# Two modulated layers: long convolution, neighbourhood and differential attention, gated merge, FFN

A Trainium2 kernel in raw Bass, and a series of changes to it. Each change is traced through the code, then its result is given.

Each engine has its own instruction stream, and each stream covers two layers. SP streams weight strips and modulation strips from DRAM. GPSIMD splits each weight strip into a high and a low part, and PE forms three products per weight tile into PSUM. ACT copies PSUM out and applies the table functions, while DVE does the elementwise work, the maxima and the low halves of the split operands. SBUF buffers are placed by hand with `keep` and `at`, and many `at` buffers share bytes across phases. Counting semaphores order the engines against each other, and DVE drains order some accesses inside DVE.

## The inputs

The reference program's inputs, by name, type and shape:

~~~text
x_prompt: float32 [1, 128, 1024]
x_sample: float32 [1, 512, 1024]
cache_na_k: float32 [1, 2, 128, 8, 64]
cache_na_v: float32 [1, 2, 128, 8, 64]
cache_da_k: float32 [1, 2, 128, 8, 64]
cache_da_v: float32 [1, 2, 128, 8, 64]
c: float32 [1, 1024]
c_ctx: float32 [1024]
w_ada: float32 [2, 1024, 6144]
b_ada: float32 [2, 6144]
norm_mix: float32 [2, 1024]
norm_ffn: float32 [2, 1024]
w_in: float32 [2, 1024, 7680]
hy_conv_w: float32 [2, 3, 1536]
hy_conv_b: float32 [2, 1536]
hy_filt_w1: float32 [2, 33, 64]
hy_filt_b1: float32 [2, 64]
hy_filt_w2: float32 [2, 64, 64]
hy_filt_b2: float32 [2, 64]
hy_filt_w3: float32 [2, 64, 2048]
hy_filt_freq: float32 [2, 64]
hy_bias: float32 [2, 2, 512]
na_rpb: float32 [2, 8, 15, 31]
da_lambda: float32 [2, 4, 32]
da_subln: float32 [2, 64]
w_lift: float32 [2, 3, 512, 1024]
w_out: float32 [2, 1024, 1024]
w_ffn_in: float32 [2, 1024, 5632]
w_ffn_out: float32 [2, 2816, 1024]
norm_final: float32 [1024]
~~~

## The kernel

This version passes the check below. Parts that the changes do not touch are left out, as marked.

~~~python
import math
from contextlib import ExitStack
import numpy as np
import concourse.bass as bass
from concourse import mybir
F32 = mybir.dt.float32
F32R = mybir.dt.float32r
BF16 = mybir.dt.bfloat16
ALU = mybir.AluOpType
ACT = mybir.ActivationFunctionType
AX = mybir.AxisListType.X
DEPTH = 2
D = 1024
KD = D // 128
C = 128
L = 512
T = C + L
HALF = T // 2
NT = T // 128
BW = 512
KB = BW // 128
HEADS = 8
GW = 64
ROWS = L // GW
BLK = 16
DFF = 2816
KF = DFF // 128
KFH = KF // 2
FEAT = 33
HID = 64
EPS = 1e-6
NEG = -1e30
DA_SCALE = 32 ** -0.5
TW = T + 2
LAT0 = C + 1
N_UHY, N_NA, N_DA, N_MERGE, N_OUT = 12, 12, 12, 36, 8
N_FIN, N_FOUT = 2 * KFH, KFH
S_UHY = 0
S_NA = S_UHY + N_UHY
S_DA = S_NA + N_NA
S_MERGE = S_DA + N_DA
S_OUT = S_MERGE + N_MERGE
S_FFN = S_OUT + N_OUT
STRIPS = S_FFN + 2 * (N_FIN + N_FOUT)
N_ADA = 6 * KD
ADA_SLOTS = 3
NA_BLOCKS = [[0, 1], [0, 1, 2], [1, 2, 3], [2, 3]]
NA_BIAS0 = [2, 1, 1, 0]
MASK0 = [0, 2, 5, 8]
P_BADA, P_NMIX, P_NFFN, P_CW, P_CB, P_HB, P_END = 0, 48, 56, 64, 100, 112, 120
R_SUB, R_LAM, R_LI, R_END = 0, 64, 192, 194
W_LA, W_LB, W_CA, W_CB, W_EPS, W_M0, W_END = 0, 1, 2, 3, 4, 5, 7
def build(nc, a):
    ctx = ExitStack()
    with ctx:
        def sem(name):
            return ctx.enter_context(nc.semaphore(name))
        top = [-(-nc.sbuf_base // 32) * 32]
        def keep(name, shape, dt):
            size = int(np.prod(shape[1:])) * (2 if dt == BF16 else 4)
            t = nc.alloc_sbuf_tensor_at(name, list(shape), dt, offset=top[0])
            top[0] += -(-size // 32) * 32
            return t
# ... lines 64 to 81 left out
        amod = keep("amod", [128, 2, KD, 2], F32)
        linv = keep("linv", [128, 16], F32)
        mx = keep("mx", [128, 4], F32)
        nmx = keep("nmx", [128, 4], F32)
        sums = keep("sums", [128, 2, 40], F32)
        rsum = keep("rsum", [128, 2, 40], F32)
        coef = keep("coef", [128, 4], F32)
        lamt = keep("lamt", [128, 72], F32)
        ssq = keep("ssq", [128, 40], F32)
        base = top[0]
        def at(name, kib, shape, dt=F32):
            size = int(np.prod(shape[1:])) * (2 if dt == BF16 else 4)
            off = base + int(round(kib * 1024))
            assert off % 4 == 0 and off + size <= nc.sbuf_usable_end, (name, off + size)
            return nc.alloc_sbuf_tensor_at(name, list(shape), dt, offset=off)
# ... lines 97 to 142 left out
        NRPB = 7 * 31 + 48
        rpbr = at("rpbr", 131.5, [128, HEADS, NRPB])
        nap = [at(f"nap{i}", 140 + 2 * i, [128, 512]) for i in range(2)]
        napt = [at(f"napt{i}", 144 + 2 * i, [128, 4, 128]) for i in range(2)]
        nkout = at("nkout", 148, [128, BW])
        daq = at("daq", 71, [128, KB, T])
        dak = at("dak", 81, [128, KB, T])
        yda_hi = at("yda_hi", 71, [128, KB, T], F32R)
        yda_lo = at("yda_lo", 81, [128, KB, T], F32R)
        dav = at("dav", 91, [128, NT, BW])
        dao = at("dao", 111.5, [128, NT, BW])
        dckt = at("dckt", 121.5, [128, BW])
        dcv = at("dcv", 123.5, [128, BW])
        dckz = at("dckz", 125.5, [128, 2, KB, 128])
        dkz = at("dkz", 129.5, [128, 2, KB, 128])
        dp1 = [at(f"dp1{i}", 133.5 + 5 * i, [128, 640]) for i in range(2)]
        dp2 = [at(f"dp2{i}", 136 + 5 * i, [128, 640]) for i in range(2)]
        dpt = [at(f"dpt{i}", 143.5 + 2.5 * i, [128, 5, 128]) for i in range(2)]
        dsw = at("dsw", 143.5, [128, L])
        draw = [at(f"draw{i}", 133.5 + 2.5 * i, [128, T]) for i in range(2)]
        dkout = at("dkout", 148.5, [128, BW])
        dosq = at("dosq", 125.5, [128, NT, BW])
        mghi = at("mghi", 111.5, [128, KD, T], F32R)
        mglo = at("mglo", 131.5, [128, KD, T], F32R)
        sig = [at(f"sig{i}", 91 + 2.5 * i, [128, T]) for i in range(2)]
        macc = [at(f"macc{i}", 96 + 2.5 * i, [128, T]) for i in range(2)]
        ahi = at("ahi", 57.5, [128, KFH, T], F32R)
        alo = at("alo", 86, [128, KFH, T], F32R)
# ... lines 171 to 174 left out
        PS = ctx.enter_context(nc.psum_tensor("PS", [128, 8, 512], F32))
        PSF = PS[:, :, :].rearrange("p b n -> p (b n)")
        spectra = nc.dram_tensor("spectra", [2, NT, 128, 3, BW], F32, kind="Internal").ap()
        def pair(p):
            return PS[:, 2 * p:2 * p + 2, 0:HALF]
        def halves(ap):
            return ap.rearrange("p (h n) -> p h n", h=2)
# ... lines 182 to 251 left out
        s_drope = sem("da_rope")
        s_dv = sem("da_v_sum")
        s_dve = sem("da_v_kept")
        s_dcache = sem("da_cache_in")
        s_dct = sem("da_turned")
        s_dce = sem("da_turn_kept")
        s_dkz = sem("da_own_keys")
        s_lamv = sem("lambda_dots")
        s_lame = sem("lambda_exp")
        s_ds = sem("da_scores")
        s_dm = sem("da_max")
        s_dp = sem("da_probs")
        s_da = sem("da_diff")
# ... lines 265 to 295 left out
        def end_layer(eng, lay, clears=False):
            eng.drain().then_inc(s_layer_end, 1)
            if clears:
                eng.wait_ge(s_layer_end, 3)
                eng.sem_clear(layer_sems)
                eng.sem_inc(s_cleared, 1)
            eng.wait_ge(s_cleared, lay + 1)
        block = ctx.enter_context(nc.Block())
        def grid(ap):
            return ap.rearrange("p (r b c) -> p b r c", r=ROWS, b=4)
        def rows_of(ap):
            return ap.rearrange("p (r c) -> p r c", c=BLK)
        def blocks_of(ap):
            return ap.rearrange("p (b r c) -> p b r c", b=4, c=BLK)
        @block.sync
        def _(sp):
            for dst, src in ((xin[:, :, :], a["x_in"]), (ident[:, :], a["ident"]), (cin[:, :, :], a["cond"]),
                             (identb[:, :], a["identb"]), (ones[:, :], a["ones"]), (maskb[:, :, :], a["maskb"]),
                             (ropec[:, :], a["ropec"]), (ropes[:, :], a["ropes"]), (wcol[:, :], a["wcol"]),
                             (nfin[:, :], a["nfin"])):
                sp.dma_start(dst, src).then_inc(s_const, 16)
            with sp.Fori(0, DEPTH) as lay:
                with sp.Fori(0, N_ADA // ADA_SLOTS) as i:
                    for j in range(ADA_SLOTS):
                        n = lay * N_ADA + i * ADA_SLOTS + j
                        sp.wait_ge(s_merged_free, lay + 1)
                        sp.sem_inc(s_ada_turn, 1)
                        sp.wait_ge(ada_used, n + 1)
                        sp.dma_start(ada[j][:, :, :].rearrange("p k n -> p (k n)"),
                                     a["w_ada"][n]).then_inc(ada_in[j], 16)
                with sp.Fori(0, STRIPS // 2) as i:
                    for j in range(2):
                        n = lay * STRIPS + i * 2 + j
                        sp.wait_ge(w_split, n + 1)
                        sp.dma_start(wraw[j][:, :, :].rearrange("p k n -> p (k n)"),
                                     a["w_strips"][n]).then_inc(w_in[j], 16)
        @block.gpsimd
        def _(pool):
            pool.sem_inc(w_split, 2)
            with pool.Fori(0, DEPTH * STRIPS // 2) as i:
                for j in range(2):
                    pool.wait_ge(w_in[j], 16 * (i + 1))
                    pool.wait_ge(w_used, 2 * i + j + 1)
                    pool.sem_inc(s_turn, 1)
                    raw, hi, lo = (w[j][:, :, :].rearrange("p k n -> p (k n)") for w in (wraw, whi, wlo))
                    nc.gpsimd.tensor_scalar(hi, raw, 1.0, None, ALU.mult)
                    pool.drain()
                    nc.gpsimd.tensor_tensor(lo, raw, hi, ALU.subtract).then_inc(w_split, 1)
        @block.tensor
        def _(pe):
            pe.sem_inc(w_used, 2)
            pe.sem_inc(ada_used, ADA_SLOTS)
            pe.sem_inc(s_merged_free, 1)
            def tiles_of(lay, idx, slot, work):
                pe.wait_ge(w_split, lay * STRIPS + idx + 3)
                for t, (kt, hi, lo, p, start, stop, done) in enumerate(work):
                    out = pair(p)
                    for m, (w, mv) in enumerate(((whi, hi), (whi, lo), (wlo, hi))):
                        for h in range(2):
                            ins = pe.matmul(out[:, h, :], w[slot][:, kt, :], mv[:, h * HALF:(h + 1) * HALF],
                                            start=start and m == 0, stop=stop and m == 2)
                    if done is not None:
                        ins.then_inc(done, 1)
                pe.drain().then_inc(w_used, 1) if done is not None else ins.then_inc(w_used, 1)
            def h_work(p, done, n=KD):
                return [(k, hhi[:, k, :], hlo[:, k, :], p, k == 0, k == KD - 1,
                         done if k == KD - 1 else None) for k in range(KD)]
# ... lines 363 to 378 left out
            def norm_sums(waits):
                for k in range(KD):
                    pe.wait_ge(s_sq, waits + k + 1)
                    for h in range(2):
                        ins = pe.matmul(PS[:, h, 0:HALF], ones[:, :], sq[k % 2][:, h * HALF:(h + 1) * HALF],
                                        start=(k == 0), stop=(k == KD - 1))
                    ins.then_inc(s_ss, 1)
# ... lines 386 to 396 left out
            with pe.Fori(0, DEPTH) as lay:
# ... lines 398 to 400 left out
                def ada_strips(n):
                    for _ in range(n):
                        m = ada_n[0]
                        if m == N_ADA:
                            return
                        ada_n[0] += 1
                        j = m % ADA_SLOTS
                        pe.wait_ge(ada_in[j], 16 * (lay * (N_ADA // ADA_SLOTS) + m // ADA_SLOTS + 1))
                        for k in range(KD):
                            ins = pe.matmul(PS[:, 7, 2 * m:2 * m + 2], ada[j][:, k, :], cs[:, k, :],
                                            start=(k == 0), stop=(k == KD - 1))
                        ins.then_inc(ada_used, 1)
# ... lines 413 to 425 left out
                for n in range(4 * NT):
# ... lines 427 to 429 left out
                    pe.matmul(PS[:, n % 4, :], farg[:, i * 128:(i + 1) * 128], fw3[:, q, :],
                              start=True, stop=True).then_inc(s_hmm, 1)
                    if n % 2:
                        ada_strips(1)
# ... lines 434 to 489 left out
                    def forward(s, fc):
                        if s >= 2:
                            pe.wait_ge(s_y, 5 * o + s - 1)
                        for part, (lt, ct) in enumerate(((ctab, cctab), (stab, cstab))):
                            out = PS[:, 2 * (s % 2) + part, :]
                            if fc == 0:
                                ins = pe.matmul(out, ct[:, :], zt[:, 0, :], start=True, stop=True)
                            else:
                                for r in range(4):
                                    ins = pe.matmul(out, lt[:, r, (fc - 1) * 128:fc * 128], zt[:, 1 + r, :],
                                                    start=(r == 0), stop=(r == 3))
                        ins.then_inc(s_z, 1)
# ... lines 502 to 536 left out
                def na_scores(n):
# ... lines 538 to 543 left out
                    if qb == 0:
                        pe.matmul(out[:, 0:128], q, nak[r0:r0 + 64, ch, 0:C],
                                  start=True, stop=True).then_inc(s_ns, 1)
                        return
                    j = qb - 1
# ... lines 549 to 554 left out
                    pe.matmul(out[:, cache0:cache0 + 128], q, nckT[r0:r0 + 64, ch, :],
                              start=True, stop=True).then_inc(s_ns, 1)
                def na_turn(n):
                    qb = n // HEADS
                    nk = 1 if qb == 0 else len(NA_BLOCKS[qb - 1]) + 1
                    pe.wait_ge(s_np, n + 1)
                    if n >= 2:
                        pe.wait_ge(s_npt, n - 1)
                    for i in range(nk):
                        ins = pe.transpose(PS[:, 2 + n % 2, i * 128:(i + 1) * 128],
                                           nap[n % 2][:, i * 128:(i + 1) * 128], ident[:, :])
                    ins.then_inc(s_nt, 1)
# ... lines 567 to 607 left out
                pe.wait_ge(s_drope, 8)
                for c in range(KB):
                    ins = pe.transpose(PS[:, 7, c * 128:(c + 1) * 128], dak[:, c, 0:C], ident[:, :])
                ins.then_inc(s_dct, 1)
                pe.wait_ge(s_dve, 5)
                pe.wait_ge(s_dce, 2)
                pe.wait_ge(s_dkz, 1)
                def da_scores(n):
                    qb, h = n // HEADS, n % HEADS
                    if n >= 2:
                        pe.wait_ge(s_dp, n - 1)
                        pe.wait_ge(s_dpt, n - 1)
                    b = 3 * (n % 2)
                    for m in range(2):
                        f0 = h * 64 + m * 32
                        r0, ch = f0 % 128, f0 // 128
                        q = daq[r0:r0 + 32, ch, qb * 128:(qb + 1) * 128]
                        r1 = r0 - 32 * m
                        own = (dkz if qb == 0 else dckz)[r1:r1 + 64, m, ch, :]
                        if qb:
                            pe.matmul(PS[:, b + 2 * m, :], q, dak[r0:r0 + 32, ch, C:T], start=True, stop=True)
                        ins = pe.matmul(PS[:, b + 1, 384 * m:384 * m + 128],
                                        daq[r1:r1 + 64, ch, qb * 128:(qb + 1) * 128], own, start=True, stop=True)
                    ins.then_inc(s_ds, 1)
                def da_turn(n):
                    qb = n // HEADS
                    pe.wait_ge(s_da, n + 1)
                    if n >= 1:
                        pe.wait_ge(s_dpt, n)
                    if qb:
                        for i in range(4):
                            pe.transpose(PS[:, 6, i * 128:(i + 1) * 128], dp1[n % 2][:, i * 128:(i + 1) * 128],
                                         ident[:, :])
                    pe.transpose(PS[:, 3 * (n % 2) + 1, 128:256], dp1[n % 2][:, 512:640],
                                 ident[:, :]).then_inc(s_dt, 1)
                def da_pv(n):
                    qb, h = n // HEADS, n % HEADS
                    pe.wait_ge(s_dpt, n + 1)
                    if h == 0 and qb >= 1:
                        pe.wait_ge(s_do, qb)
                    hc = slice(h * 64, (h + 1) * 64)
                    vs = [(4, dav[:, 0, hc])] if qb == 0 else \
                        [(i, dav[:, 1 + i, hc]) for i in range(4)] + [(4, dcv[:, hc])]
                    for r, (i, v) in enumerate(vs):
                        ins = pe.matmul(PS[:, 7, hc], dpt[n % 2][:, i, :], v, start=(r == 0), stop=(r == len(vs) - 1))
                    ins.then_inc(s_dpv, 1)
                da_scores(0)
                for n in range(40):
                    if n + 1 < 40:
                        da_scores(n + 1)
                    da_turn(n)
                    if n >= 1:
                        da_pv(n - 1)
                da_pv(39)
                pe.wait_ge(s_don, 1)
                for qb in range(NT):
                    if qb >= 2:
                        pe.wait_ge(s_yda, qb - 1)
                    for c in range(KB):
                        ins = pe.transpose(PS[:, qb % 2, c * 128:(c + 1) * 128],
# ... lines 668 to 671 left out
                with pe.Fori(0, 2) as i:
                    for mp in range(2):
                        for b in range(3):
                            g = i * 12 + mp * 6 + b * 2
                            s0 = S_MERGE + i * 18 + mp * 9 + b * 3
                            sl = (mp * 9 + b * 3) % 2
                            pe.wait_ge(s_lused, g + 2)
                            tiles_of(lay, s0, sl, [
                                (4 * m + k, ys[b][0][:, k, :], ys[b][1][:, k, :], m, k == 0, k == KB - 1,
                                 s_lift if k == KB - 1 else None) for m in range(2) for k in range(KB)])
                            for m in range(2):
                                pe.wait_ge(s_sig, g + m + 1)
                                tiles_of(lay, s0 + 1 + m, (sl + 1 + m) % 2, h_work(2 + m, s_gate))
                pe.wait_ge(s_mg, 8)
                pe.wait_ge(s_sig, 26)
                for m in range(KD):
                    if m >= 4:
                        pe.wait_ge(s_x, m - 3)
                    tiles_of(lay, S_OUT + m, m % 2, [
                        (k, mghi[:, k, :], mglo[:, k, :], m % 4, k == 0, k == KD - 1,
                         s_o if k == KD - 1 else None) for k in range(KD)])
                pe.wait_ge(s_x, 8)
                norm_sums(8)
# ... lines 695 to 700 left out
                    def ffn_in(i, j, slot):
                        pe.wait_ge(s_gact, f * KFH + i * 2 + j + 1)
                        for u in range(2):
                            tiles_of(lay, s0 + (i * 2 + j) * 2 + u, (slot + u) % 2,
                                     h_work(2 * j + u, s_fi if u else None))
# ... lines 706 to 733 left out
        def _(act):
            A = nc.scalar.activation
            def norm_squares(waits, xwait):
                for k in range(KD):
                    if xwait is not None:
                        act.wait_ge(xwait[0], xwait[1] + k + 1)
                    if k >= 2:
                        act.wait_ge(s_ss, waits + k - 1)
                    A(sq[k % 2][:, :], x[:, k, :], ACT.Square).then_inc(s_sq, 1)
            def norm_root(waits):
                act.wait_ge(s_ss, waits + KD)
                A(halves(rstd[:, :]), PS[:, 0:2, 0:HALF], ACT.Sqrt, bias=wcol[:, W_EPS:W_EPS + 1],
                  scale=1.0 / D).then_inc(s_rt, 1)
            def norm_apply(waits, which):
                shift = 24 * which
                for k in range(KD):
                    act.wait_ge(s_t, waits + k + 1)
                    if k >= 2:
                        act.wait_ge(s_h, waits + k - 1)
                    for sgm, cols in enumerate((slice(0, C), slice(C, T))):
                        A(hf[k % 2][:, cols], tn[k % 2][:, cols], ACT.Identity,
                          bias=mod[:, shift + k, sgm:sgm + 1], scale=amod[:, which, k, sgm:sgm + 1])
                    act.drain()
                    A(hhi[:, k, :], hf[k % 2][:, :], ACT.Copy).then_inc(s_hi, 1)
            act.wait_ge(s_const, 160)
            A(csig[:, :, :], cin[:, :, :], ACT.Sigmoid).then_inc(s_csig, 1)
            act.wait_ge(s_xev, 2 * NT)
            with act.Fori(0, DEPTH) as lay:
# ... lines 762 to 799 left out
                act.wait_ge(s_l1, 1)
                norm_squares(0, None)
                norm_root(0)
                act.wait_ge(s_modr, 1)
                norm_apply(0, 0)
                for b in range(2):
                    act.wait_ge(s_spout[b], 16 * 5)
                for b in range(2):
                    for col in (0, LAT0, LAT0 + 1 + L):
                        nc.scalar.activation(rawu[b][:, col:col + 1], ones[:, 0:1], ACT.Copy, scale=0.0)
                act.wait_ge(s_h, 8)
                for n in range(12):
                    act.wait_ge(s_u, n + 1)
                    if n >= 2:
                        act.wait_ge(s_uconv, n - 1)
                    r = rawu[n % 2]
                    g = grid(r[:, LAT0 + 1:LAT0 + 1 + L])
                    p0, p1 = PS[:, 2 * (n % 4), :], PS[:, 2 * (n % 4) + 1, :]
                    A(r[:, 1:1 + C], p0[:, 0:C], ACT.Copy)
                    A(g[:, 0], rows_of(p0[:, C:C + 128]), ACT.Copy)
                    A(g[:, 1, 0:4], rows_of(p0[:, C + 128:HALF]), ACT.Copy)
                    A(g[:, 1, 4:8], rows_of(p1[:, 0:64]), ACT.Copy)
                    A(g[:, 2:4], p1[:, 64:HALF].rearrange("p (b r c) -> p b r c", b=2, c=BLK),
                      ACT.Copy).then_inc(s_uraw, 1)
                for o in range(2):
                    def load_spectrum(s):
                        fc = FC_ORDER[s]
                        parts = 3 if fc < 2 else 2
                        u = 5 * o + s
                        if u >= 2:
                            act.wait_ge(s_y, u - 1)
                        act.dma_start(hld[u % 2][:, 0:parts, :], spectra[o, fc, :, 0:parts, :]).then_inc(
                            s_hld[u % 2], 16)
                    load_spectrum(0)
                    load_spectrum(1)
                    for i in range(NT):
                        act.wait_ge(s_ztm, 5 * o + i + 1)
                        A(zt[:, i, :], PS[:, i % 4, :], ACT.Copy).then_inc(s_zt, 1)
                    for s in range(2, NT):
                        load_spectrum(s)
                    for c in range(KB):
# ... lines 841 to 844 left out
                        A(ztmp[c % 2][:, 0:T + 1], uhy[:, c, 0:T + 1], ACT.Copy,
                          scale=par[:, P_HB + 4 * o + c:P_HB + 4 * o + c + 1]).then_inc(s_zb, 1)
                        if o == 1:
                            act.wait_ge(s_zn, 4 * o + c + 1)
                            if c == 0:
                                act.wait_ge(s_z, 10)
                            A(yhy_hi[:, c, 0:C], ztmp[c % 2][:, 0:C], ACT.Copy)
                            A(blocks_of(yhy_hi[:, c, C:T]), grid(ztmp[c % 2][:, LAT0:LAT0 + L]), ACT.Copy).then_inc(s_yhi, 1)
                act.wait_ge(s_yhy, 4)
                act.dma_start(nckt[:, :], a["cache_na_k"][lay]).then_inc(s_ncache, 16)
                act.dma_start(ncv[:, :], a["cache_na_v"][lay]).then_inc(s_ncache, 16)
                act.dma_start(rpbr[:, :, :], a["rpb"][lay]).then_inc(s_ncache, 16)
                for n in range(8):
                    act.wait_ge(s_nq, n + 1)
                    dst, sc = (naq, 0.125) if n < 4 else (nak, 1.0)
                    A(halves(dst[:, n % 4, :]), pair(n % 4), ACT.Copy, scale=sc).then_inc(s_nqe, 1)
                act.wait_ge(s_nv, 1)
                for i in range(NT):
                    A(nav[:, i, :], PS[:, i, :], ACT.Copy).then_inc(s_nve, 1)
                act.wait_ge(s_nve, 1)
                act.dma_start(a["new_na_v"][lay], nav[:, 0, :]).then_inc(s_ko, 16)
                act.wait_ge(s_nct, 1)
                A(nckT[:, :, :].rearrange("p c n -> p (c n)"), PS[:, 6, :], ACT.Copy).then_inc(s_nce, 1)
                act.wait_ge(s_nct, 2)
                A(nkout[:, :], PS[:, 7, :], ACT.Copy).then_inc(s_nce, 1)
                act.wait_ge(s_nce, 2)
                act.dma_start(a["new_na_k"][lay], nkout[:, :]).then_inc(s_ko, 16)
                for n in range(40):
# ... lines 873 to 878 left out
                    A(nap[n % 2][:, 0:nk], src, ACT.Exp, bias=nmx[:, n % 2:n % 2 + 1], scale=1.0,
                      accum_out=sums[:, 0, n:n + 1]).then_inc(s_np, 1)
                for qb in range(NT):
                    act.wait_ge(s_noT, qb + 1)
                    src = PS[:, 6 + qb % 2, :]
                    A(yna_hi[:, :, qb * 128:(qb + 1) * 128], src.rearrange("p (c n) -> p c n", c=KB),
                      ACT.Copy).then_inc(s_nyhi, 1)
                act.wait_ge(s_yna, 5)
                act.wait_ge(s_ko, 16 * 2)
# ... lines 888 to 891 left out
                for n in range(8):
                    act.wait_ge(s_dq, n + 1)
                    if n >= 2:
                        act.wait_ge(s_drope, n - 1)
                    A(halves(draw[n % 2][:, :]), pair(n % 4), ACT.Copy).then_inc(s_dqe, 1)
                act.wait_ge(s_dv, 1)
                for i in range(NT):
                    A(dav[:, i, :], PS[:, i, :], ACT.Copy).then_inc(s_dve, 1)
                act.wait_ge(s_dve, 1)
                act.dma_start(a["new_da_v"][lay], dav[:, 0, :]).then_inc(s_ko, 16)
                act.wait_ge(s_dct, 1)
                for m in range(2):
                    ins = A(dckz[:, m].rearrange("p c n -> p (c n)"), PS[:, 6, :], ACT.Copy,
                            scale=wcol[:, W_M0 + m:W_M0 + m + 1])
                ins.then_inc(s_dce, 1)
                act.wait_ge(s_dct, 2)
                A(dkout[:, :], PS[:, 7, :], ACT.Copy).then_inc(s_dce, 1)
                act.wait_ge(s_dce, 2)
                act.dma_start(a["new_da_k"][lay], dkout[:, :]).then_inc(s_ko, 16)
                def da_exp(n):
                    qb, b = n // HEADS, 3 * (n % 2)
# ... lines 913 to 921 left out
                    A(dp2[n % 2][:, 0:hi2], s2, ACT.Exp, bias=nmx[:, q + 1:q + 2], scale=DA_SCALE,
                      accum_out=sums[:, 1, n:n + 1]).then_inc(s_dp, 1)
                def da_keep(n):
                    qb = n // HEADS
                    act.wait_ge(s_dt, n + 1)
                    if n >= 2:
                        act.wait_ge(s_dpv, n - 1)
                    if qb:
                        A(dpt[n % 2][:, 0:4, :].rearrange("p i n -> p (i n)"), PS[:, 6, :], ACT.Copy)
                    A(dpt[n % 2][:, 4, :], PS[:, 3 * (n % 2) + 1, 128:256], ACT.Copy).then_inc(s_dpt, 1)
                for n in range(40):
                    da_exp(n)
# ... lines 934 to 937 left out
                A(ssq[:, :], ssq[:, :], ACT.Sqrt, bias=wcol[:, W_EPS:W_EPS + 1],
                  scale=1.0 / 64).then_inc(s_dsr, 1)
                for qb in range(NT):
                    act.wait_ge(s_doT, qb + 1)
                    A(yda_hi[:, :, qb * 128:(qb + 1) * 128], PS[:, qb % 2, :].rearrange("p (c n) -> p c n", c=KB),
                      ACT.Copy).then_inc(s_dyhi, 1)
                act.wait_ge(s_ko, 16 * 4)
                with act.Fori(0, 4) as i:
                    for b in range(3):
                        for m in range(2):
                            g = i * 6 + b * 2 + m
                            act.wait_ge(s_gate, g + 1)
                            act.wait_ge(s_lused, g + 1)
                            A(halves(sig[m][:, :]), pair(2 + m), ACT.Sigmoid).then_inc(s_sig, 1)
                    for m in range(2):
                        act.wait_ge(s_macc, i * 2 + m + 1)
                        A(mghi[:, 2 * i + m, :], macc[m][:, :], ACT.Copy).then_inc(s_mhi, 1)
                norm_squares(8, (s_x, 0))
                norm_root(8)
                norm_apply(8, 1)
                for f in range(2):
                    if f:
                        act.wait_ge(s_xf, 8)
                    def ffn_act(i, j):
                        c = f * KFH + i * 2 + j
                        act.wait_ge(s_fi, c + 1)
                        act.wait_ge(s_gact, c + 1)
                        A(halves(silu[j][:, :]), pair(2 * j), ACT.Silu).then_inc(s_silu, 1)
                        act.wait_ge(s_gact, c + 3)
                        A(ahi[:, i * 2 + j, :], gact[j][:, :], ACT.Copy).then_inc(s_ahi, 1)
                    with act.Fori(0, KFH // 2) as i:
                        for j in range(2):
# ... lines 970 to 975 left out
        def _(dve):
            V = nc.vector
# ... lines 978 to 981 left out
                def low(k):
                    dve.wait_ge(s_hi, waits + k + 1)
                    V.tensor_tensor(hlo[:, k, :], hf[k % 2][:, :], hhi[:, k, :], ALU.subtract).then_inc(s_h, 1)
# ... lines 985 to 998 left out
            with dve.Fori(0, DEPTH) as lay:
# ... lines 1000 to 1022 left out
                def even_odd(o):
                    for i in range(NT):
                        V.tensor_tensor(heo[:, i, 0, :], hfull[:, i, 2 * o, :], hfull[:, i, 2 * o + 1, :], ALU.add)
                        ins = V.tensor_tensor(heo[:, i, 1, :], hfull[:, i, 2 * o, :], hfull[:, i, 2 * o + 1, :],
                                              ALU.subtract)
                    ins.then_inc(s_heo, 1)
# ... lines 1029 to 1061 left out
                                           ALU.mult, ALU.add).then_inc(s_uconv, 1)
                for o in range(2):
                    for s, fc in enumerate(FC_ORDER):
                        u = 5 * o + s
                        dve.wait_ge(s_z, u + 1)
                        dve.wait_ge(s_hld[u % 2], 16 * (u // 2 + 1))
                        dve.drain()
                        zr, zs = PS[:, 2 * (s % 2), :], PS[:, 2 * (s % 2) + 1, :]
                        h = hld[u % 2]
                        for t, (z, part) in enumerate(((zr, 0), (zs, 1), (zr, 1), (zs, 2 if fc < 2 else 0))):
                            V.tensor_tensor(yt[:, t, :], z, h[:, part, :], ALU.mult)
                        dve.drain()
                        V.tensor_tensor(yr[s % 2][:, 0, :], yt[:, 0, :], yt[:, 1, :], ALU.subtract)
# ... lines 1075 to 1102 left out
                def na_max(n):
# ... lines 1104 to 1118 left out
                    dve.drain()
                    V.tensor_scalar(nmx[:, n % 2:n % 2 + 1], m, -1.0, None, ALU.mult).then_inc(s_nm, 1)
                def na_keep(n):
                    qb = n // HEADS
                    nk = 1 if qb == 0 else len(NA_BLOCKS[qb - 1]) + 1
                    dve.wait_ge(s_nt, n + 1)
                    if n >= 2:
                        dve.wait_ge(s_npv, n - 1)
                    V.tensor_copy(napt[n % 2][:, 0:nk, :].rearrange("p b n -> p (b n)"),
                                  PS[:, 2 + n % 2, 0:nk * 128]).then_inc(s_npt, 1)
                def na_out(qb):
                    dve.wait_ge(s_npv, 8 * qb + 8)
                    V.reciprocal(rsum[:, 0, 8 * qb:8 * qb + 8], sums[:, 0, 8 * qb:8 * qb + 8])
                    dve.drain()
                    V.tensor_tensor(nao[:, qb, :].rearrange("p (h d) -> p h d", h=HEADS),
                                    PS[:, 4 + qb % 2, :].rearrange("p (h d) -> p h d", h=HEADS),
                                    rsum[:, 0, 8 * qb:8 * qb + 8].unsqueeze(2).broadcast_to([128, HEADS, 64]),
                                    ALU.mult).then_inc(s_no, 1)
# ... lines 1137 to 1158 left out
                for n in range(8):
                    dst, r = (daq, daq, daq, daq, dak, dak, dak, dak)[n], draw[n % 2]
                    dve.wait_ge(s_dqe, n + 1 + 4)
                    dve.drain()
                    V.stream_shuffle(dsw[:, :], r[:, C:T], [i ^ 1 for i in range(32)])
                    V.tensor_copy(dst[:, n % 4, 0:C], r[:, 0:C])
                    V.tensor_tensor(dst[:, n % 4, C:T], r[:, C:T], ropec[:, :], ALU.mult)
                    dve.drain()
                    V.tensor_tensor(dsw[:, :], dsw[:, :], ropes[:, :], ALU.mult)
                    dve.drain()
                    V.tensor_tensor(dst[:, n % 4, C:T], dst[:, n % 4, C:T], dsw[:, :], ALU.add).then_inc(s_drope, 1)
                dve.drain()
                for m in range(2):
                    ins = V.tensor_scalar(dkz[:, m], dak[:, :, 0:C], wcol[:, W_M0 + m:W_M0 + m + 1], None, ALU.mult)
                ins.then_inc(s_dkz, 1)
                def da_max(n):
                    qb, b, q = n // HEADS, 3 * (n % 2), 2 * (n % 2)
                    dve.wait_ge(s_ds, n + 1)
                    lo1, hi2 = (0, 640) if qb else (512, 128)
                    V.tensor_reduce(mx[:, q:q + 1], PSF[:, 512 * b + lo1:512 * b + 640], AX, ALU.max)
                    V.tensor_reduce(mx[:, q + 1:q + 2],
                                    PSF[:, 512 * (b + 1) + 384:512 * (b + 1) + 384 + hi2], AX, ALU.max)
                    dve.drain()
                    V.tensor_scalar(nmx[:, q:q + 2], mx[:, q:q + 2], -DA_SCALE, None, ALU.mult).then_inc(s_dm, 1)
                def da_diff(n):
                    qb, q = n // HEADS, 2 * (n % 2)
# ... lines 1185 to 1196 left out
                def da_out(qb):
                    dve.wait_ge(s_dpv, 8 * qb + 8)
                    V.reciprocal(rsum[:, 0, 8 * qb:8 * qb + 8], sums[:, 0, 8 * qb:8 * qb + 8])
                    dve.drain()
                    V.tensor_tensor(dao[:, qb, :].rearrange("p (h d) -> p h d", h=HEADS),
                                    PS[:, 7, :].rearrange("p (h d) -> p h d", h=HEADS),
                                    rsum[:, 0, 8 * qb:8 * qb + 8].unsqueeze(2).broadcast_to([128, HEADS, 64]),
                                    ALU.mult).then_inc(s_do, 1)
# ... lines 1205 to 1232 left out
                    V.tensor_tensor(yda_lo[:, :, cols], PS[:, qb % 2, :].rearrange("p (c n) -> p c n", c=KB),
                                    yda_hi[:, :, cols], ALU.subtract).then_inc(s_yda, 1)
                with dve.Fori(0, 4) as i:
                    for b in range(3):
                        for m in range(2):
                            g = i * 6 + b * 2 + m
                            if b == 0:
                                dve.drain()
                            dve.wait_ge(s_lift, g + 1)
                            dve.wait_ge(s_sig, g + 1 + 2)
                            if b == 0:
                                ins = V.tensor_tensor(halves(macc[m][:, :]), halves(sig[m][:, :]), pair(m), ALU.mult)
                            else:
                                ins = V.tensor_tensor(halves(sig[m][:, :]), halves(sig[m][:, :]), pair(m), ALU.mult)
                                dve.drain()
                                ins = V.tensor_tensor(macc[m][:, :], macc[m][:, :], sig[m][:, :], ALU.add)
                            ins.then_inc(s_lused, 1)
                            if b == 2:
# ... lines 1251 to 1255 left out
                def add_to_x(m, p, gate, done):
                    p0, p1 = PS[:, 2 * p, :], PS[:, 2 * p + 1, :]
                    for src, cols, sgm in ((p0[:, 0:C], slice(0, C), 0), (p0[:, C:HALF], slice(C, HALF), 1),
                                           (p1[:, 0:HALF], slice(HALF, T), 1)):
                        ins = V.scalar_tensor_tensor(x[:, m, cols], src, mod[:, gate + m, sgm:sgm + 1],
                                                     x[:, m, cols], ALU.mult, ALU.add)
                    ins.then_inc(done, 1)
                for m in range(KD):
                    dve.wait_ge(s_o, m + 1)
                    add_to_x(m, m % 4, 16, s_x)
                dve.drain().then_inc(s_merged_free, 1)
                norm_apply(8, 2)
                for f in range(2):
                    def ffn_mul(i, j):
                        c = f * KFH + i * 2 + j
                        dve.drain()
                        dve.wait_ge(s_silu, c + 1)
                        V.tensor_tensor(halves(gact[j][:, :]), halves(silu[j][:, :]), pair(2 * j + 1),
                                        ALU.mult).then_inc(s_gact, 1)
                        dve.wait_ge(s_ahi, c + 1)
                        V.tensor_tensor(alo[:, i * 2 + j, :], gact[j][:, :], ahi[:, i * 2 + j, :],
                                        ALU.subtract).then_inc(s_act, 1)
                    with dve.Fori(0, KFH // 2) as i:
# ... lines 1279 to 1295 left out
        @block.sync
        def _(sp):
            for n in range(2 * NT):
                i, g = n // 2, n % 2
                sp.wait_ge(s_yo, n + 1)
                sp.dma_start(a["y"][:, i, g * 512:(g + 1) * 512], yo[:, i, g * 512:(g + 1) * 512]).then_inc(s_out, 16)
            sp.wait_ge(s_out, 16 * 10)
SPECTRA = [("A", 0), ("B", 0), ("alt", 0), ("A", 1), ("B", 1), ("alt", 1),
           ("A", 2), ("B", 2), ("A", 3), ("B", 3), ("A", 4), ("B", 4)]
FC_ORDER = [1, 2, 3, 4, 0]
MAGIC = 1.5 * 2.0 ** 23
def _two_pi_parts():
    rest, parts = 2 * math.pi, []
    for bits in (10, 10):
        scale = 2.0 ** (bits - math.ceil(math.log2(rest)))
        part = math.floor(rest * scale) / scale
        parts.append(part)
        rest -= part
    return parts + [float(np.float32(rest))]
TWO_PI = _two_pi_parts()
PI_BELOW = float(np.nextafter(np.float32(math.pi), np.float32(0)))
def grid_rows(src):
    return bass.AP(src.tensor, src.offset, [list(src.ap[0]), [31, ROWS], [1, BLK]])
TOKENS = np.arange(L).reshape(ROWS, 4, BLK).transpose(1, 0, 2).reshape(-1)
def constants():
# ... lines 1321 to 1324 left out
    def tables(size):
        k = np.arange(size)
        ang = np.pi * ((k[:, None] * k[None, :]) % (2 * size)) / size
        cos, sin = np.cos(ang).astype(f), np.sin(ang).astype(f)
        fwd, inv = sin.copy(), sin.copy()
        fwd[:, 0] = inv[0, :] = 1 - 2 * (k % 2)
        return cos, fwd, inv
# ... lines 1332 to 1336 left out
    for size in (C, L):
# ... lines 1338 to 1340 left out
        ang = f(2 * math.pi / size) * pos[:, None] * bands[None, :]
        feats.append(np.concatenate([t[:, None], np.cos(ang), -np.sin(ang)], axis=-1).astype(f))
        deltas = np.linspace(math.log(1e-2) / 1.5, math.log(1e-2) / 0.3, BW).astype(f)
        decays.append(np.exp(-t[:, None] * np.abs(deltas)[None, :]).astype(f))
    n["feats"] = np.ascontiguousarray(np.concatenate(feats).T)
    n["decay"] = np.ascontiguousarray(np.concatenate(decays).reshape(NT, 128, BW).transpose(1, 0, 2))
    wc = np.zeros((128, W_END), f)
    for col, size in ((W_LA, L), (W_CA, C)):
        wc[:, col] = wc[:, col + 1] = 1.0 / size
        wc[0, col], wc[0, col + 1] = 0.5 / size, 0.0
    wc[:, W_EPS] = EPS
    for m in range(2):
        wc[:, W_M0 + m] = (np.arange(128) // 32) % 2 == m
    n["wcol"] = wc
    pos = np.arange(L)[TOKENS]
    inv = (10000.0 ** (-np.arange(8, dtype=f) / 8)).astype(f)
    ang = np.concatenate([(pos // GW).astype(f)[:, None] * inv, (pos % GW).astype(f)[:, None] * inv], axis=-1)
    p = np.arange(128)
    n["ropec"] = np.ascontiguousarray(np.cos(ang).astype(f)[:, (p % 32) // 2].T)
    sign = np.where(p % 2 == 0, -1.0, 1.0).astype(f)
    n["ropes"] = np.ascontiguousarray((np.sin(ang).astype(f)[:, (p % 32) // 2] * sign).T)
    col = lambda b: BLK * b + np.arange(128) % BLK
    mask = np.zeros((128, 10, 128), f)
    for j, blocks in enumerate(NA_BLOCKS):
# ... lines 1365 to 1373 left out
def kernel(**inputs):
# ... lines 1375 to 1383 left out
    def chunks(v):
        v = v.reshape(v.shape[:-1] + (-1, 128))
        return np.moveaxis(v, -1, 0).reshape(128, -1)
    def cols(w, c0, k=KD):
        return w[:, c0:c0 + 128].reshape(k, 128, 128).transpose(1, 0, 2).reshape(128, -1)
# ... lines 1389 to 1437 left out
    for k, v in n.items():
        v = np.ascontiguousarray(v)
        arrays[f"in_{k}"] = v
        aps[k] = nc.dram_tensor(f"in_{k}", v.shape, mb.dt.from_np(v.dtype), kind="ExternalInput").ap()
    for k, s in outs.items():
        aps[k] = nc.dram_tensor(f"out_{k}", s, mb.dt.float32, kind="ExternalOutput").ap()
# ... lines 1444 to 1452 left out
~~~

## The check

Each version is built for the chip and then run in the instruction-level simulator with its race detector on. The run must end, and the outputs must be finite and agree with the reference within bounds. A version can fail by a data race (a PSUM bank conflict among them), a semaphore race, a deadlock, NaN or inf, wrong values, a read of memory that it has not written, or a refusal by the build. The simulator fills memory that was never written with NaN and refuses most reads of bytes that still belong to an earlier tile.

## Change 1, to the kernel above

~~~diff
--- before.py
+++ after.py
@@ -49,7 +49,7 @@
 MASK0 = [0, 2, 5, 8]
 P_BADA, P_NMIX, P_NFFN, P_CW, P_CB, P_HB, P_END = 0, 48, 56, 64, 100, 112, 120
 R_SUB, R_LAM, R_LI, R_END = 0, 64, 192, 194
-W_LA, W_LB, W_CA, W_CB, W_EPS, W_M0, W_END = 0, 1, 2, 3, 4, 5, 7
+W_LA, W_LB, W_CA, W_CB, W_EPS, W_END = 0, 1, 2, 3, 4, 5
 def build(nc, a):
     ctx = ExitStack()
     with ctx:
@@ -153,15 +153,14 @@
         dao = at("dao", 111.5, [128, NT, BW])
         dckt = at("dckt", 121.5, [128, BW])
         dcv = at("dcv", 123.5, [128, BW])
-        dckz = at("dckz", 125.5, [128, 2, KB, 128])
-        dkz = at("dkz", 129.5, [128, 2, KB, 128])
-        dp1 = [at(f"dp1{i}", 133.5 + 5 * i, [128, 640]) for i in range(2)]
-        dp2 = [at(f"dp2{i}", 136 + 5 * i, [128, 640]) for i in range(2)]
-        dpt = [at(f"dpt{i}", 143.5 + 2.5 * i, [128, 5, 128]) for i in range(2)]
-        dsw = at("dsw", 143.5, [128, L])
-        draw = [at(f"draw{i}", 133.5 + 2.5 * i, [128, T]) for i in range(2)]
-        dkout = at("dkout", 148.5, [128, BW])
-        dosq = at("dosq", 125.5, [128, NT, BW])
+        dckT = at("dckT", 125.5, [128, KB, 128])
+        dp1 = [at(f"dp1{i}", 127.5 + 5 * i, [128, 640]) for i in range(2)]
+        dp2 = [at(f"dp2{i}", 130 + 5 * i, [128, 640]) for i in range(2)]
+        dpt = [at(f"dpt{i}", 137.5 + 2.5 * i, [128, 5, 128]) for i in range(2)]
+        draw = [at(f"draw{i}", 142.5 + 2.5 * i, [128, T]) for i in range(2)]
+        dsw = at("dsw", 147.5, [128, L])
+        dkout = at("dkout", 149.5, [128, BW])
+        dosq = at("dosq", 127.5, [128, NT, BW])
         mghi = at("mghi", 111.5, [128, KD, T], F32R)
         mglo = at("mglo", 131.5, [128, KD, T], F32R)
         sig = [at(f"sig{i}", 91 + 2.5 * i, [128, T]) for i in range(2)]
@@ -255,7 +254,6 @@
         s_dcache = sem("da_cache_in")
         s_dct = sem("da_turned")
         s_dce = sem("da_turn_kept")
-        s_dkz = sem("da_own_keys")
         s_lamv = sem("lambda_dots")
         s_lame = sem("lambda_exp")
         s_ds = sem("da_scores")
@@ -318,7 +316,7 @@
                 with sp.Fori(0, N_ADA // ADA_SLOTS) as i:
                     for j in range(ADA_SLOTS):
                         n = lay * N_ADA + i * ADA_SLOTS + j
-                        sp.wait_ge(s_merged_free, lay + 1)
+                        sp.wait_ge(s_merged_free, lay)
                         sp.sem_inc(s_ada_turn, 1)
                         sp.wait_ge(ada_used, n + 1)
                         sp.dma_start(ada[j][:, :, :].rearrange("p k n -> p (k n)"),
@@ -345,7 +343,6 @@
         def _(pe):
             pe.sem_inc(w_used, 2)
             pe.sem_inc(ada_used, ADA_SLOTS)
-            pe.sem_inc(s_merged_free, 1)
             def tiles_of(lay, idx, slot, work):
                 pe.wait_ge(w_split, lay * STRIPS + idx + 3)
                 for t, (kt, hi, lo, p, start, stop, done) in enumerate(work):
@@ -611,7 +608,6 @@
                 ins.then_inc(s_dct, 1)
                 pe.wait_ge(s_dve, 5)
                 pe.wait_ge(s_dce, 2)
-                pe.wait_ge(s_dkz, 1)
                 def da_scores(n):
                     qb, h = n // HEADS, n % HEADS
                     if n >= 2:
@@ -622,12 +618,10 @@
                         f0 = h * 64 + m * 32
                         r0, ch = f0 % 128, f0 // 128
                         q = daq[r0:r0 + 32, ch, qb * 128:(qb + 1) * 128]
-                        r1 = r0 - 32 * m
-                        own = (dkz if qb == 0 else dckz)[r1:r1 + 64, m, ch, :]
+                        own = (dak[r0:r0 + 32, ch, 0:C] if qb == 0 else dckT[r0:r0 + 32, ch, :])
                         if qb:
                             pe.matmul(PS[:, b + 2 * m, :], q, dak[r0:r0 + 32, ch, C:T], start=True, stop=True)
-                        ins = pe.matmul(PS[:, b + 1, 384 * m:384 * m + 128],
-                                        daq[r1:r1 + 64, ch, qb * 128:(qb + 1) * 128], own, start=True, stop=True)
+                        ins = pe.matmul(PS[:, b + 1, 384 * m:384 * m + 128], q, own, start=True, stop=True)
                     ins.then_inc(s_ds, 1)
                 def da_turn(n):
                     qb = n // HEADS
@@ -900,10 +894,7 @@
                 act.wait_ge(s_dve, 1)
                 act.dma_start(a["new_da_v"][lay], dav[:, 0, :]).then_inc(s_ko, 16)
                 act.wait_ge(s_dct, 1)
-                for m in range(2):
-                    ins = A(dckz[:, m].rearrange("p c n -> p (c n)"), PS[:, 6, :], ACT.Copy,
-                            scale=wcol[:, W_M0 + m:W_M0 + m + 1])
-                ins.then_inc(s_dce, 1)
+                A(dckT[:, :, :].rearrange("p c n -> p (c n)"), PS[:, 6, :], ACT.Copy).then_inc(s_dce, 1)
                 act.wait_ge(s_dct, 2)
                 A(dkout[:, :], PS[:, 7, :], ACT.Copy).then_inc(s_dce, 1)
                 act.wait_ge(s_dce, 2)
@@ -1167,10 +1158,6 @@
                     V.tensor_tensor(dsw[:, :], dsw[:, :], ropes[:, :], ALU.mult)
                     dve.drain()
                     V.tensor_tensor(dst[:, n % 4, C:T], dst[:, n % 4, C:T], dsw[:, :], ALU.add).then_inc(s_drope, 1)
-                dve.drain()
-                for m in range(2):
-                    ins = V.tensor_scalar(dkz[:, m], dak[:, :, 0:C], wcol[:, W_M0 + m:W_M0 + m + 1], None, ALU.mult)
-                ins.then_inc(s_dkz, 1)
                 def da_max(n):
                     qb, b, q = n // HEADS, 3 * (n % 2), 2 * (n % 2)
                     dve.wait_ge(s_ds, n + 1)
@@ -1236,8 +1223,6 @@
                     for b in range(3):
                         for m in range(2):
                             g = i * 6 + b * 2 + m
-                            if b == 0:
-                                dve.drain()
                             dve.wait_ge(s_lift, g + 1)
                             dve.wait_ge(s_sig, g + 1 + 2)
                             if b == 0:
@@ -1268,7 +1253,6 @@
                 for f in range(2):
                     def ffn_mul(i, j):
                         c = f * KFH + i * 2 + j
-                        dve.drain()
                         dve.wait_ge(s_silu, c + 1)
                         V.tensor_tensor(halves(gact[j][:, :]), halves(silu[j][:, :]), pair(2 * j + 1),
                                         ALU.mult).then_inc(s_gact, 1)
@@ -1349,8 +1333,6 @@
         wc[:, col] = wc[:, col + 1] = 1.0 / size
         wc[0, col], wc[0, col + 1] = 0.5 / size, 0.0
     wc[:, W_EPS] = EPS
-    for m in range(2):
-        wc[:, W_M0 + m] = (np.arange(128) // 32) % 2 == m
     n["wcol"] = wc
     pos = np.arange(L)[TOKENS]
     inv = (10000.0 ** (-np.arange(8, dtype=f) / 8)).astype(f)
~~~

The change drops dkz, dckz and their wcol masks, feeds 32-row slices of dak and dckT to da_scores, moves the DA buffers, shifts the s_merged_free count, and removes three DVE drains. Two things are to be checked: whether the matmuls writing bank b + 1 from different row groups never overlap in time, and whether each b == 0 write of macc[m] is ordered after DVE's earlier accesses to it.

With `n = 0`, `da_scores` has `qb = 0`, `h = 0` and `b = 0`. For `m = 0`, `r0` is 0; for `m = 1`, `r0` is 32. `if qb:` is false, so the two products into `PS[:, b + 1, 384 * m:384 * m + 128]` follow each other with no wait between them. Their stationary operand `q` is now 32 rows starting at partition 0, then at partition 32: two row groups. Both write 128 columns of bank 1 on all 128 partitions. The Trainium skill (TensorE page) states that matmuls in different row groups run concurrently, and its PSUM page that two such writes to one bank and quadrant collide. The kernel above used `r1 = 0` for both, one 64-row tile.

At `macc[m]`, the waits on `s_lift` and `s_sig` lead back through `s_lused` to DVE's last `b == 2` add of the trip before, and no printed line shows them to reach a DVE instruction after it. Without the drain, a DVE read of `macc[m]` issued behind that add could be left uncovered: a possible second hole. The merge loop comes after `da_pv(39)`, so the unordered pair in bank 1 is met first.

Verdict: it fails with a data race.

Result: the version failed with a data race.

~~~text
PsumBankConflict: PSUM bank conflict (core 0): PE WRITE(PS) and the earlier PE WRITE(PS) both use PSUM bank 1, partitions 0-31, and nothing orders them: the earlier instruction is PE instruction #2727 and engine PE is only synchronized with PE instructions through #2726. PSUM collision: two Tensor Engine matmuls from different row tiles (stationary operands at SBUF partitions 0 and 32, tiling mode 32x128) write the same PSUM bank quadrant (partitions 0-127 and 0-127) without ordering. The PE array runs different row tiles of one tiling mode concurrently; on trn2 this is NRT error 1004 (PSUM_COLLISION) at 4 or more fp32 columns per matmul and silently wrong sums at 1-2 columns. Order the two with a semaphore wait, or put them on different banks. (neuron-cc's scheduler fences such pairs, in a pass concourse does not run; Tile serializes the accesses to each PSUM bank.)
[cut]
~~~

## Change 2, to the kernel above

~~~diff
--- before.py
+++ after.py
@@ -318,7 +318,7 @@
                 with sp.Fori(0, N_ADA // ADA_SLOTS) as i:
                     for j in range(ADA_SLOTS):
                         n = lay * N_ADA + i * ADA_SLOTS + j
-                        sp.wait_ge(s_merged_free, lay + 1)
+                        sp.wait_ge(s_merged_free, lay)
                         sp.sem_inc(s_ada_turn, 1)
                         sp.wait_ge(ada_used, n + 1)
                         sp.dma_start(ada[j][:, :, :].rearrange("p k n -> p (k n)"),
@@ -345,7 +345,6 @@
         def _(pe):
             pe.sem_inc(w_used, 2)
             pe.sem_inc(ada_used, ADA_SLOTS)
-            pe.sem_inc(s_merged_free, 1)
             def tiles_of(lay, idx, slot, work):
                 pe.wait_ge(w_split, lay * STRIPS + idx + 3)
                 for t, (kt, hi, lo, p, start, stop, done) in enumerate(work):
@@ -1236,11 +1235,10 @@
                     for b in range(3):
                         for m in range(2):
                             g = i * 6 + b * 2 + m
-                            if b == 0:
-                                dve.drain()
                             dve.wait_ge(s_lift, g + 1)
                             dve.wait_ge(s_sig, g + 1 + 2)
                             if b == 0:
+                                dve.drain()
                                 ins = V.tensor_tensor(halves(macc[m][:, :]), halves(sig[m][:, :]), pair(m), ALU.mult)
                             else:
                                 ins = V.tensor_tensor(halves(sig[m][:, :]), halves(sig[m][:, :]), pair(m), ALU.mult)
@@ -1268,7 +1266,6 @@
                 for f in range(2):
                     def ffn_mul(i, j):
                         c = f * KFH + i * 2 + j
-                        dve.drain()
                         dve.wait_ge(s_silu, c + 1)
                         V.tensor_tensor(halves(gact[j][:, :]), halves(silu[j][:, :]), pair(2 * j + 1),
                                         ALU.mult).then_inc(s_gact, 1)
~~~

The change lowers the s_merged_free wait by one with PE's initial increment removed, moves the b == 0 merge drain behind its two waits, and removes the drain in ffn_mul. Two things are to be checked: whether each layer's ada loads still follow the previous layer's s_merged_free increment, and whether ffn_mul's write of gact[j] is ordered after every earlier read of it.

`dve.drain().then_inc(s_merged_free, 1)` stands once per layer, after the eight `add_to_x` calls of the mix. The kernel above added one increment from PE and waited for `lay + 1`, so 1 and then 2. The waits are now 0 and 1 with PE's increment gone. Layer 0's loads now wait only for `ada_used`, and layer 1 loads still need DVE's increment from layer 0.

For chunk `c` within a half, the latest earlier reads of `gact[j]` are those of chunk c − 2. ACT's copy into `ahi` is covered by `dve.wait_ge(s_ahi, c + 1)` in that chunk's own call. Product c waits for Silu c, which ACT issues after its `ahi` copy of c − 1, and that copy waited on `s_gact` for product c − 1. This product stands behind subtraction c − 2 in DVE's queue, which the Trainium skill (PSUM page) calls strict FIFO, so its increment covers that read.

Chunk 11 opens the second half behind `act.wait_ge(s_xf, 8)`, the first half's eight residual chunks, each summed over all eleven `alo` chunks. The merge drain, moved behind its waits, still directly precedes the `b == 0` product.

Verdict: it passes the check.

Result: the version passed the check.

## Change 3, on top of change 2

~~~diff
--- before.py
+++ after.py
@@ -1346,8 +1346,6 @@
         wc[:, col] = wc[:, col + 1] = 1.0 / size
         wc[0, col], wc[0, col + 1] = 0.5 / size, 0.0
     wc[:, W_EPS] = EPS
-    for m in range(2):
-        wc[:, W_M0 + m] = (np.arange(128) // 32) % 2 == m
     n["wcol"] = wc
     pos = np.arange(L)[TOKENS]
     inv = (10000.0 ** (-np.arange(8, dtype=f) / 8)).astype(f)
~~~

The change deletes the host loop that fills wcol columns W_M0 and W_M0 + 1, and leaves the device code as it is. Two things are to be checked: whether those two columns hold the row masks by which dckz and dkz are scaled, and whether the bank b + 1 products in da_scores sum exactly the 32 feature rows of their m.

`wc = np.zeros((128, W_END), f)` has seven columns. From there to `n["wcol"] = wc`, the loop over `W_LA` and `W_CA` sets columns 0 to 3, and `wc[:, W_EPS] = EPS` sets column 4. Columns 5 and 6, which are `W_M0` and `W_M0 + 1`, stay zero. ACT writes `dckz[:, m]` with `scale=wcol[:, W_M0 + m:W_M0 + m + 1]`, and DVE multiplies `dak[:, :, 0:C]` by the same column into `dkz[:, m]`. Both buffers are therefore zero for both values of `m`.

The product into bank `b + 1` contracts 64 rows of `daq` with `own`, and the mask was to keep the 32 rows of its `m`. Now it keeps none, and all 128 columns are 0. For `qb = 0` these are the only scores that `da_max` reads, so each softmax is uniform over 128 keys whatever the query. For `qb >= 1` the 128 cache keys score 0 beside 512 true latent scores. The sums stay positive, so everything is finite. The wrong attention enters `x` through the merge, and layer 1's keys and values are computed from that `x`.

Verdict: it gives wrong values.

Result: the version gave wrong values.

~~~text
output 0 (1, 128, 1024): relative error 8.504e-01 (under 2e-2 is asked for); farthest at (0, 9, 474): -54.37843322753906 for 24.129100799560547
output 1 (1, 512, 1024): relative error 1.116e+00 (under 2e-2 is asked for); farthest at (0, 230, 777): 90.75473022460938 for -21.474380493164062
output 2 (1, 2, 128, 8, 64): relative error 5.154e-01 (under 2e-2 is asked for); farthest at (0, 1, 80, 0, 15): 4.518695831298828 for -6.002809047698975
output 3 (1, 2, 128, 8, 64): relative error 5.138e-01 (under 2e-2 is asked for); farthest at (0, 1, 46, 1, 31): 8.77560043334961 for -0.763397216796875
output 4 (1, 2, 128, 8, 64): relative error 5.151e-01 (under 2e-2 is asked for); farthest at (0, 1, 67, 4, 51): -3.246490240097046 for 6.595399856567383
[cut]
~~~

## Change 4, on top of change 2

~~~diff
--- before.py
+++ after.py
@@ -49,7 +49,7 @@
 MASK0 = [0, 2, 5, 8]
 P_BADA, P_NMIX, P_NFFN, P_CW, P_CB, P_HB, P_END = 0, 48, 56, 64, 100, 112, 120
 R_SUB, R_LAM, R_LI, R_END = 0, 64, 192, 194
-W_LA, W_LB, W_CA, W_CB, W_EPS, W_M0, W_END = 0, 1, 2, 3, 4, 5, 7
+W_LA, W_LB, W_CA, W_CB, W_EPS, W_END = 0, 1, 2, 3, 4, 5
 def build(nc, a):
     ctx = ExitStack()
     with ctx:
@@ -153,15 +153,14 @@
         dao = at("dao", 111.5, [128, NT, BW])
         dckt = at("dckt", 121.5, [128, BW])
         dcv = at("dcv", 123.5, [128, BW])
-        dckz = at("dckz", 125.5, [128, 2, KB, 128])
-        dkz = at("dkz", 129.5, [128, 2, KB, 128])
-        dp1 = [at(f"dp1{i}", 133.5 + 5 * i, [128, 640]) for i in range(2)]
-        dp2 = [at(f"dp2{i}", 136 + 5 * i, [128, 640]) for i in range(2)]
-        dpt = [at(f"dpt{i}", 143.5 + 2.5 * i, [128, 5, 128]) for i in range(2)]
-        dsw = at("dsw", 143.5, [128, L])
-        draw = [at(f"draw{i}", 133.5 + 2.5 * i, [128, T]) for i in range(2)]
-        dkout = at("dkout", 148.5, [128, BW])
-        dosq = at("dosq", 125.5, [128, NT, BW])
+        dckT = at("dckT", 125.5, [128, KB, 128])
+        dp1 = [at(f"dp1{i}", 127.5 + 5 * i, [128, 640]) for i in range(2)]
+        dp2 = [at(f"dp2{i}", 130 + 5 * i, [128, 640]) for i in range(2)]
+        dpt = [at(f"dpt{i}", 137.5 + 2.5 * i, [128, 5, 128]) for i in range(2)]
+        draw = [at(f"draw{i}", 142.5 + 2.5 * i, [128, T]) for i in range(2)]
+        dsw = at("dsw", 147.5, [128, L])
+        dkout = at("dkout", 149.5, [128, BW])
+        dosq = at("dosq", 127.5, [128, NT, BW])
         mghi = at("mghi", 111.5, [128, KD, T], F32R)
         mglo = at("mglo", 131.5, [128, KD, T], F32R)
         sig = [at(f"sig{i}", 91 + 2.5 * i, [128, T]) for i in range(2)]
@@ -255,7 +254,6 @@
         s_dcache = sem("da_cache_in")
         s_dct = sem("da_turned")
         s_dce = sem("da_turn_kept")
-        s_dkz = sem("da_own_keys")
         s_lamv = sem("lambda_dots")
         s_lame = sem("lambda_exp")
         s_ds = sem("da_scores")
@@ -610,7 +608,6 @@
                 ins.then_inc(s_dct, 1)
                 pe.wait_ge(s_dve, 5)
                 pe.wait_ge(s_dce, 2)
-                pe.wait_ge(s_dkz, 1)
                 def da_scores(n):
                     qb, h = n // HEADS, n % HEADS
                     if n >= 2:
@@ -621,12 +618,10 @@
                         f0 = h * 64 + m * 32
                         r0, ch = f0 % 128, f0 // 128
                         q = daq[r0:r0 + 32, ch, qb * 128:(qb + 1) * 128]
-                        r1 = r0 - 32 * m
-                        own = (dkz if qb == 0 else dckz)[r1:r1 + 64, m, ch, :]
+                        own = (dak[r0:r0 + 32, ch, 0:C] if qb == 0 else dckT[r0:r0 + 32, ch, :])
                         if qb:
                             pe.matmul(PS[:, b + 2 * m, :], q, dak[r0:r0 + 32, ch, C:T], start=True, stop=True)
-                        ins = pe.matmul(PS[:, b + 1, 384 * m:384 * m + 128],
-                                        daq[r1:r1 + 64, ch, qb * 128:(qb + 1) * 128], own, start=True, stop=True)
+                        ins = pe.matmul(PS[:, b + 1, 384 * m:384 * m + 128], q, own, start=True, stop=True)
                     ins.then_inc(s_ds, 1)
                 def da_turn(n):
                     qb = n // HEADS
@@ -804,7 +799,7 @@
                 for b in range(2):
                     act.wait_ge(s_spout[b], 16 * 5)
                 for b in range(2):
-                    for col in (0, LAT0, LAT0 + 1 + L):
+                    for col in (0, LAT0, TW + 1):
                         nc.scalar.activation(rawu[b][:, col:col + 1], ones[:, 0:1], ACT.Copy, scale=0.0)
                 act.wait_ge(s_h, 8)
                 for n in range(12):
@@ -899,10 +894,7 @@
                 act.wait_ge(s_dve, 1)
                 act.dma_start(a["new_da_v"][lay], dav[:, 0, :]).then_inc(s_ko, 16)
                 act.wait_ge(s_dct, 1)
-                for m in range(2):
-                    ins = A(dckz[:, m].rearrange("p c n -> p (c n)"), PS[:, 6, :], ACT.Copy,
-                            scale=wcol[:, W_M0 + m:W_M0 + m + 1])
-                ins.then_inc(s_dce, 1)
+                A(dckT[:, :, :].rearrange("p c n -> p (c n)"), PS[:, 6, :], ACT.Copy).then_inc(s_dce, 1)
                 act.wait_ge(s_dct, 2)
                 A(dkout[:, :], PS[:, 7, :], ACT.Copy).then_inc(s_dce, 1)
                 act.wait_ge(s_dce, 2)
@@ -1064,7 +1056,6 @@
                         u = 5 * o + s
                         dve.wait_ge(s_z, u + 1)
                         dve.wait_ge(s_hld[u % 2], 16 * (u // 2 + 1))
-                        dve.drain()
                         zr, zs = PS[:, 2 * (s % 2), :], PS[:, 2 * (s % 2) + 1, :]
                         h = hld[u % 2]
                         for t, (z, part) in enumerate(((zr, 0), (zs, 1), (zr, 1), (zs, 2 if fc < 2 else 0))):
@@ -1166,10 +1157,6 @@
                     V.tensor_tensor(dsw[:, :], dsw[:, :], ropes[:, :], ALU.mult)
                     dve.drain()
                     V.tensor_tensor(dst[:, n % 4, C:T], dst[:, n % 4, C:T], dsw[:, :], ALU.add).then_inc(s_drope, 1)
-                dve.drain()
-                for m in range(2):
-                    ins = V.tensor_scalar(dkz[:, m], dak[:, :, 0:C], wcol[:, W_M0 + m:W_M0 + m + 1], None, ALU.mult)
-                ins.then_inc(s_dkz, 1)
                 def da_max(n):
                     qb, b, q = n // HEADS, 3 * (n % 2), 2 * (n % 2)
                     dve.wait_ge(s_ds, n + 1)
@@ -1238,7 +1225,6 @@
                             dve.wait_ge(s_lift, g + 1)
                             dve.wait_ge(s_sig, g + 1 + 2)
                             if b == 0:
-                                dve.drain()
                                 ins = V.tensor_tensor(halves(macc[m][:, :]), halves(sig[m][:, :]), pair(m), ALU.mult)
                             else:
                                 ins = V.tensor_tensor(halves(sig[m][:, :]), halves(sig[m][:, :]), pair(m), ALU.mult)
@@ -1346,8 +1332,6 @@
         wc[:, col] = wc[:, col + 1] = 1.0 / size
         wc[0, col], wc[0, col + 1] = 0.5 / size, 0.0
     wc[:, W_EPS] = EPS
-    for m in range(2):
-        wc[:, W_M0 + m] = (np.arange(128) // 32) % 2 == m
     n["wcol"] = wc
     pos = np.arange(L)[TOKENS]
     inv = (10000.0 ** (-np.arange(8, dtype=f) / 8)).astype(f)
~~~

The change replaces dkz and dckz with 32-row slices of dak and dckT, moves the DA buffers, zeroes rawu column TW + 1 instead of LAT0 + 1 + L, and removes three DVE drains. Two things are to be checked: whether every rawu pad column the convolution reads has been written, and whether matmuls into bank b + 1 from different row groups never overlap in time.

`LAT0` is 129 and `L` is 512, so `LAT0 + 1 + L` is 642, which is `TW`; `TW + 1` is 643. ACT's copies fill columns 1 to 128 and 130 to 641 of `rawu`, and the pad loop now fills 0, 129 and 643. Column 642 is skipped. `P_CW` to `P_CB` spans 36 columns, three taps for each of twelve chunks. `uhy` keeps the latents from `LAT0` to column 640, one below their place in `rawu`, so output u takes `rawu` columns u, u + 1 and u + 2. Output 640, the last latent, reads column 642. `at` gives the same bytes to one buffer after another, so that column can still belong to an earlier buffer, and the simulator refuses such a read. A chip would take the leftover bytes as the last latent's neighbour.

In `da_scores`, n = 0 now sends 32-row products from partitions 0 and 32 into bank 1 with no wait between them. Different row groups run concurrently, so they collide: a second fault. The convolution of chunk 0 stands earlier in the layer, on `rawu[0]`, and is met first.

Verdict: it reads memory that it has not written, or goes out of bounds.

Result: the version read memory that it had not written, or went out of bounds.

~~~text
RuntimeError: Attempt to read data for sbuf tensor rawu0_116 (id: 73) accessed memory that's potentially conflicting with
  - hst0_92 (line 96, 
~~~
